# Batched product of two transposed operands, bf16 inputs, fp32 sums

A Trainium2 kernel in Tile, and a series of changes to it. Each change is traced through the code, then its result is given.

The kernel multiplies sixteen pairs of 512 by 512 matrices, with batches alternating between two sets of cast and transpose buffers. SP loads `a` and `b` in fp32, ACT and DVE cast them to bf16, and PE transposes `b` by moving pairs of bf16 values as fp32 words into `bt_ps`, from which DVE copies them to `bt_sb`. PE then runs two halves per batch into `o_ps[0]` and `o_ps[1]`; DVE copies the first half to `o_sb` and ACT the second, and ACT and SP store batch pairs, the last pair one batch at a time. PE takes counts from `bc_go`, `bt_go`, `ac_go`, `od_go` and `oa_go` by waiting and decrementing, while `turned` and `summed` only rise and tell the other engines how far PE has come. The PE loop is a hardware loop of eight trips, and its last trip runs one surplus transpose, which the final `cast_b` covers with an extra count.

## The reference

~~~python
import numpy as np
def setup_inputs():
    batch, m, k, n = 16, 512, 512, 512
    return {
        "a": np.random.randn(batch, k, m).astype(np.float32),
        "b": np.random.randn(batch, n, k).astype(np.float32),
    }
def reference(a: np.ndarray, b: np.ndarray) -> np.ndarray:
    return np.matmul(a.transpose(0, 2, 1), b.transpose(0, 2, 1)).astype(np.float32)
import numpy as _np_drawn
_drawn = setup_inputs
def setup_inputs():
    _np_drawn.random.seed(27415084)
    return _drawn()
~~~

## The kernel

This version passes the check below.

~~~python
from contextlib import ExitStack
import concourse.bass as bass
import concourse.tile as tile
from concourse import bass_utils, mybir
from concourse.masks import make_identity
from concourse._compat import with_exitstack
@with_exitstack
def kernel_body(
    ctx: ExitStack,
    tc: tile.TileContext,
    a: bass.AP,
    b: bass.AP,
    out: bass.AP,
):
    nc = tc.nc
    P = 128
    B, K, M = a.shape
    _, N, _ = b.shape
    KO = K // P
    KJ = KO // 2
    MO = M // P
    NO = N // P
    assert B % 2 == 0 and B > 8
    f32 = mybir.dt.float32
    cdt = mybir.dt.bfloat16
    a_v = a.rearrange("b (ki ko) m -> b ki ko m", ko=KO)
    b_v = b.rearrange("b (ni no) k -> b ni no k", no=NO)
    out_v = out.rearrange("b (mi mo) n -> b mi mo n", mo=MO)
    LOADS = 4
    OUTS = 5
    LAG = 3
    TAIL = 3
    H = B // 2
    STORED = H - (H - OUTS) + 1
    stored = tc.alloc_semaphore("stored")
    all_stored = nc.sync.alloc_register("all_stored")
    with tc.tile_critical():
        sb = lambda name, shape, dt: ctx.enter_context(nc.sbuf_tensor(name, shape, dt))
        ps = lambda name, shape, dt: ctx.enter_context(nc.psum_tensor(name, shape, dt))
        sem = tc.alloc_semaphore
        a_sb = [sb(f"a_sb{s}", [P, KO, M], f32) for s in range(LOADS)]
        b_sb = [sb(f"b_sb{s}", [P, NO, K], f32) for s in range(LOADS)]
        o_sb = [sb(f"o_sb{s}", [P, 2, MO, N], f32) for s in range(OUTS)]
        a_bf = [sb(f"a_bf{s}", [P, KO, M], cdt) for s in range(2)]
        b_bf = [sb(f"b_bf{s}", [P, NO, K], cdt) for s in range(2)]
        bt_sb = [sb(f"bt_sb{s}", [P, KJ, N], f32) for s in range(2)]
        identity = sb("identity", [P, P], f32)
        bt_ps = [ps(f"bt_ps{s}", [P, KJ, NO, P], f32) for s in range(2)]
        o_ps = [ps(f"o_ps{s}", [P, MO // 2, N], f32) for s in range(2)]
        a_in = [sem(f"a_in{s}") for s in range(LOADS)]
        b_in = [sem(f"b_in{s}") for s in range(LOADS)]
        o_out = [sem(f"o_out{s}") for s in range(OUTS)]
        turned = sem("turned")
        summed = sem("summed")
        last_go = sem("last_go")
        id_go = sem("id_go")
        bc_go = sem("bc_go")
        bt_go = sem("bt_go")
        ac_go = sem("ac_go")
        od_go = sem("od_go")
        oa_go = sem("oa_go")
        def store(eng, j, part=slice(0, 2)):
            eng.dma_start(
                out_v[2 * j + part.start:2 * j + part.stop].rearrange("b p mo n -> p b mo n"),
                o_sb[j % OUTS][:, part],
            ).then_inc(o_out[j % OUTS] if j + OUTS < H else stored, 16)
        def run_sp(sp):
            for i in range(B):
                s, use = i % LOADS, i // LOADS
                if use:
                    sp.wait_ge(turned, i - LOADS + 1)
                sp.dma_start(b_sb[s][:], b_v[i]).then_inc(b_in[s], 16)
                if use:
                    sp.wait_ge(summed, MO * (i - LOADS) + 1)
                if i % 2 == 0 and i // 2 >= OUTS:
                    sp.wait_ge(o_out[i // 2 % OUTS], 16 * (i // 2 // OUTS))
                sp.dma_start(a_sb[s][:], a_v[i]).then_inc(a_in[s], 16)
            for j in range(H - TAIL, H - 1):
                sp.wait_ge(summed, MO * (2 * j + 2) + 3)
                store(sp, j)
            sp.wait_ge(summed, MO * (B - 1) + 3)
            store(sp, H - 1, slice(0, 1))
            sp.wait_ge(last_go, 3)
            store(sp, H - 1, slice(1, 2))
            sp.reg_mov(all_stored, 16 * STORED)
        def run_pool(pool):
            pool.sem_inc(od_go, 1)
            pool.sem_inc(oa_go, 1)
            pool.memset(identity[:], 0.0).then_inc(id_go, 1)
            pool.wait_ge(id_go, 1)
            pool.affine_select(
                out=identity[:],
                in_=identity[:],
                compare_op=mybir.AluOpType.not_equal,
                fill=1.0,
                base=0,
                pattern=[[-1, P]],
                channel_multiplier=1,
            ).then_inc(id_go, 1)
        def cast_a(eng, i, part, n):
            s = i % LOADS
            eng.wait_ge(a_in[s], 16 * (i // LOADS + 1))
            copy = eng.copy if eng is nc.scalar else eng.tensor_copy
            copy(a_bf[i % 2][:, part, :], a_sb[s][:, part, :]).then_inc(ac_go, n)
        def copy_out(eng, i, rm, go):
            q = rm if isinstance(rm, int) else rm.stop - 1
            eng.wait_ge(summed, MO * i + q + 1)
            copy = eng.copy if eng is nc.scalar else eng.tensor_copy
            h = q // 2
            p = rm - 2 * h if isinstance(rm, int) else slice(None)
            copy(o_sb[i // 2 % OUTS][:, i % 2, rm, :], o_ps[h][:, p, :]).then_inc(go, 1)
        def run_dve(dve):
            def cast_b(i, n=1):
                dve.wait_ge(b_in[i % LOADS], 16 * (i // LOADS + 1))
                dve.tensor_copy(b_bf[i % 2][:], b_sb[i % LOADS][:]).then_inc(bc_go, n)
            def turn(i):
                dve.wait_ge(turned, i + 1)
                dve.tensor_copy(
                    bt_sb[i % 2][:].rearrange("p j (ni no) -> p j ni no", no=NO),
                    bt_ps[i % 2][:].rearrange("p j no ni -> p j ni no"),
                ).then_inc(bt_go, 1)
            cast_b(0)
            cast_b(1)
            turn(0)
            for i in range(B - 1):
                copy_out(dve, i, slice(0, 2), od_go)
                turn(i + 1)
                if i + 2 < B:
                    cast_b(i + 2, n=1 if i + 3 < B else 2)
            cast_a(dve, B - 1, slice(KO // 2, KO), 1)
            copy_out(dve, B - 1, slice(0, 2), last_go)
        def run_act(act):
            cast_a(act, 0, slice(None), 2)
            for i in range(B - 2):
                cast_a(act, i + 1, slice(None), 2)
                copy_out(act, i, slice(2, 4), oa_go)
                j, odd = divmod(i - LAG, 2)
                if odd and 0 <= j < H - TAIL:
                    store(act, j)
            cast_a(act, B - 1, slice(0, KO // 2), 1)
            copy_out(act, B - 2, slice(2, 4), oa_go)
            copy_out(act, B - 1, 2, last_go)
            copy_out(act, B - 1, 3, last_go)
        def run_pe(pe):
            def take(s, n=1):
                pe.wait_ge(s, n).then_inc(s, -n)
            def turn(x):
                take(bc_go)
                w = b_bf[x][:].bitcast(f32).rearrange("p no (pk j) -> p no j pk", j=KJ)
                for j in range(KJ):
                    for no in range(NO):
                        last = pe.transpose(bt_ps[x][:, j, no, :], w[:, no, j, :], identity[:])
                last.then_inc(turned, 1)
            def half(x, h):
                a_r = a_bf[x][:].rearrange("p rk (pm rm) -> p rk rm pm", rm=MO)
                bt_h = bt_sb[x][:].bitcast(cdt).rearrange("p j (n h) -> p j h n", h=2)
                if h == 0:
                    take(bt_go)
                    take(ac_go, 2)
                take((od_go, oa_go)[h])
                for q in range(2):
                    for rk in range(KO):
                        last = pe.matmul(
                            o_ps[h][:, q, :],
                            a_r[:, rk, 2 * h + q, :],
                            bt_h[:, rk // 2, rk % 2, :],
                            start=(rk == 0),
                            stop=(rk == KO - 1),
                        )
                    last.then_inc(summed, 1)
            pe.wait_ge(id_go, 2)
            turn(0)
            with pe.Fori(0, B // 2) as _i:
                half(0, 0)
                turn(1)
                half(0, 1)
                half(1, 0)
                half(1, 1)
                turn(0)
        run_sp(nc.sync)
        run_pool(nc.gpsimd)
        run_dve(nc.vector)
        run_act(nc.scalar)
        run_pe(nc.tensor)
    nc.sync.wait_ge(stored, nc.sync.snap(all_stored))
_INS = ['a', 'b']
_OUTS = [((16, 512, 512), 'float32')]
def kernel(**inputs):
    import numpy as _np
    import concourse.bacc as _bacc
    import concourse.tile as _tile
    from concourse import mybir as _mybir
    from concourse.bass_utils import run_bass_kernel_spmd as _run
    nc = _bacc.Bacc("TRN2", target_bir_lowering=False, num_devices=1)
    arrays, args = {}, []
    for name in _INS:
        a = _np.ascontiguousarray(inputs[name])
        if a.dtype.kind in "iu":
            a = a.astype(_np.int64)
        arrays[f"in_{name}_dram"] = a
        args.append(nc.dram_tensor(f"in_{name}_dram", a.shape, _mybir.dt.from_np(a.dtype), kind="ExternalInput").ap())
    for i, (shape, dtype) in enumerate(_OUTS):
        dt = _mybir.dt.from_np(_np.dtype(dtype))
        args.append(nc.dram_tensor(f"out_{i}_dram", shape, dt, kind="ExternalOutput").ap())
    with _tile.TileContext(nc) as tc:
        kernel_body(tc, *args)
    r = _run(nc, [arrays], core_ids=[0])
    got = tuple(r.results[0][f"out_{i}_dram"] for i in range(len(_OUTS)))
    return got[0]
~~~

## The check

Each version is built for the chip and then run in the instruction-level simulator with its race detector on. The run must end, and the outputs must be finite and agree with the reference within bounds. A version can fail by a data race (a PSUM bank conflict among them), a semaphore race, a deadlock, NaN or inf, wrong values, a read of memory that it has not written, or a refusal by the build. The simulator fills memory that was never written with NaN and refuses most reads of bytes that still belong to an earlier tile. Tile gives a tile its slot at its first write; tiles of one tag take their slots in the order in which the code first writes them, while other ready work may be reordered; a deadlock over slots is found when the kernel is built.

## Change 1, to the kernel above

~~~diff
--- before.py
+++ after.py
@@ -19,14 +19,15 @@
     KO = K // P
     KJ = KO // 2
     MO = M // P
-    NO = N // P
+    NR = 2 * N // P
     assert B % 2 == 0 and B > 8
     f32 = mybir.dt.float32
     cdt = mybir.dt.bfloat16
     a_v = a.rearrange("b (ki ko) m -> b ki ko m", ko=KO)
-    b_v = b.rearrange("b (ni no) k -> b ni no k", no=NO)
+    b_v = b.rearrange("(p g) (ni r) k -> p (g ni) r k", g=2, r=NR)
     out_v = out.rearrange("b (mi mo) n -> b mi mo n", mo=MO)
     LOADS = 4
+    PAIRS = 3
     OUTS = 5
     LAG = 3
     TAIL = 3
@@ -39,16 +40,16 @@
         ps = lambda name, shape, dt: ctx.enter_context(nc.psum_tensor(name, shape, dt))
         sem = tc.alloc_semaphore
         a_sb = [sb(f"a_sb{s}", [P, KO, M], f32) for s in range(LOADS)]
-        b_sb = [sb(f"b_sb{s}", [P, NO, K], f32) for s in range(LOADS)]
+        b_sb = [sb(f"b_sb{s}", [P, NR, K], f32) for s in range(PAIRS)]
         o_sb = [sb(f"o_sb{s}", [P, 2, MO, N], f32) for s in range(OUTS)]
         a_bf = [sb(f"a_bf{s}", [P, KO, M], cdt) for s in range(2)]
-        b_bf = [sb(f"b_bf{s}", [P, NO, K], cdt) for s in range(2)]
+        b_bf = sb("b_bf", [P, NR, K], cdt)
         bt_sb = [sb(f"bt_sb{s}", [P, KJ, N], f32) for s in range(2)]
         identity = sb("identity", [P, P], f32)
-        bt_ps = [ps(f"bt_ps{s}", [P, KJ, NO, P], f32) for s in range(2)]
+        bt_ps = ps("bt_ps", [P, KJ, NR, P], f32)
         o_ps = [ps(f"o_ps{s}", [P, MO // 2, N], f32) for s in range(2)]
         a_in = [sem(f"a_in{s}") for s in range(LOADS)]
-        b_in = [sem(f"b_in{s}") for s in range(LOADS)]
+        b_in = [sem(f"b_in{s}") for s in range(PAIRS)]
         o_out = [sem(f"o_out{s}") for s in range(OUTS)]
         turned = sem("turned")
         summed = sem("summed")
@@ -66,10 +67,11 @@
             ).then_inc(o_out[j % OUTS] if j + OUTS < H else stored, 16)
         def run_sp(sp):
             for i in range(B):
+                for p in ([0] if i == 0 else [(i + 1) // 2] if i % 2 and i + 1 < B else []):
+                    if p >= PAIRS:
+                        sp.wait_ge(turned, p - PAIRS + 1)
+                    sp.dma_start(b_sb[p % PAIRS][:], b_v[p]).then_inc(b_in[p % PAIRS], 16)
                 s, use = i % LOADS, i // LOADS
-                if use:
-                    sp.wait_ge(turned, i - LOADS + 1)
-                sp.dma_start(b_sb[s][:], b_v[i]).then_inc(b_in[s], 16)
                 if use:
                     sp.wait_ge(summed, MO * (i - LOADS) + 1)
                 if i % 2 == 0 and i // 2 >= OUTS:
@@ -110,23 +112,31 @@
             p = rm - 2 * h if isinstance(rm, int) else slice(None)
             copy(o_sb[i // 2 % OUTS][:, i % 2, rm, :], o_ps[h][:, p, :]).then_inc(go, 1)
         def run_dve(dve):
-            def cast_b(i, n=1):
-                dve.wait_ge(b_in[i % LOADS], 16 * (i // LOADS + 1))
-                dve.tensor_copy(b_bf[i % 2][:], b_sb[i % LOADS][:]).then_inc(bc_go, n)
-            def turn(i):
-                dve.wait_ge(turned, i + 1)
+            def cast_b(p, h):
+                n = 3 if h and p + 1 == H else 1
+                r = slice(h * NR // 2, (h + 1) * NR // 2)
+                dve.wait_ge(b_in[p % PAIRS], 16 * (p // PAIRS + 1))
+                dve.tensor_copy(b_bf[:, r, :], b_sb[p % PAIRS][:, r, :]).then_inc(bc_go, n)
+            def turn(p, g):
+                dve.wait_ge(turned, p + 1)
                 dve.tensor_copy(
-                    bt_sb[i % 2][:].rearrange("p j (ni no) -> p j ni no", no=NO),
-                    bt_ps[i % 2][:].rearrange("p j no ni -> p j ni no"),
+                    bt_sb[g][:].rearrange("p j (ni r) -> p j ni r", r=NR),
+                    bt_ps[:].rearrange("p j r (g ni) -> p g j ni r", g=2)[:, g],
                 ).then_inc(bt_go, 1)
-            cast_b(0)
-            cast_b(1)
-            turn(0)
-            for i in range(B - 1):
-                copy_out(dve, i, slice(0, 2), od_go)
-                turn(i + 1)
-                if i + 2 < B:
-                    cast_b(i + 2, n=1 if i + 3 < B else 2)
+            cast_b(0, 0)
+            cast_b(0, 1)
+            turn(0, 0)
+            for p in range(H):
+                if p:
+                    dve.wait_ge(summed, MO * 2 * p)
+                turn(p, 1)
+                if p + 1 < H:
+                    cast_b(p + 1, 0)
+                copy_out(dve, 2 * p, slice(0, 2), od_go)
+                if p + 1 < H:
+                    cast_b(p + 1, 1)
+                    copy_out(dve, 2 * p + 1, slice(0, 2), od_go)
+                    turn(p + 1, 0)
             cast_a(dve, B - 1, slice(KO // 2, KO), 1)
             copy_out(dve, B - 1, slice(0, 2), last_go)
         def run_act(act):
@@ -144,18 +154,20 @@
         def run_pe(pe):
             def take(s, n=1):
                 pe.wait_ge(s, n).then_inc(s, -n)
-            def turn(x):
+            def turn(h):
                 take(bc_go)
-                w = b_bf[x][:].bitcast(f32).rearrange("p no (pk j) -> p no j pk", j=KJ)
+                w = b_bf[:].bitcast(f32).rearrange("p r (pk j) -> p r j pk", j=KJ)
                 for j in range(KJ):
-                    for no in range(NO):
-                        last = pe.transpose(bt_ps[x][:, j, no, :], w[:, no, j, :], identity[:])
-                last.then_inc(turned, 1)
+                    for r in range(h * NR // 2, (h + 1) * NR // 2):
+                        last = pe.transpose(bt_ps[:, j, r, :], w[:, r, j, :], identity[:])
+                if h:
+                    last.then_inc(turned, 1)
             def half(x, h):
                 a_r = a_bf[x][:].rearrange("p rk (pm rm) -> p rk rm pm", rm=MO)
                 bt_h = bt_sb[x][:].bitcast(cdt).rearrange("p j (n h) -> p j h n", h=2)
                 if h == 0:
-                    take(bt_go)
+                    if x == 0:
+                        take(bt_go)
                     take(ac_go, 2)
                 take((od_go, oa_go)[h])
                 for q in range(2):
@@ -170,13 +182,15 @@
                     last.then_inc(summed, 1)
             pe.wait_ge(id_go, 2)
             turn(0)
-            with pe.Fori(0, B // 2) as _i:
+            turn(1)
+            with pe.Fori(0, H) as _i:
                 half(0, 0)
+                half(0, 1)
+                take(bt_go)
+                turn(0)
+                half(1, 0)
                 turn(1)
-                half(0, 1)
-                half(1, 0)
                 half(1, 1)
-                turn(0)
         run_sp(nc.sync)
         run_pool(nc.gpsimd)
         run_dve(nc.vector)
~~~

The change loads, casts and transposes `b` two batches at a time through single `b_bf` and `bt_ps` buffers, and reorders the PE and DVE sequences to match. Two things are to be checked: whether PE's `turn` writes `bt_ps` only after both DVE copies of the previous pair have read it, and whether DVE's `turn(p, 1)` overwrites `bt_sb[1]` only after its last matmul reader.

DVE's `turn(p, g)` posts `bt_go` once per copy, in the order (0,0), (0,1), (1,0), (1,1) and so on. The Trainium skill's page "PSUM — Partial Sum Buffer" states that VectorE's queue is strict FIFO and that matmuls complete in program order. In trip p, `half(0, 0)` takes post 2p+1 and the explicit `take(bt_go)` takes post 2p+2, which is `turn(p, 1)`. Both `turn` calls of the trip follow that take, so both copies have read `bt_ps` before PE writes it.

`bt_sb[1]` is read by `half(1, 0)` and `half(1, 1)`. Each half adds two to `summed`, so the last reader in trip p-1 brings it to 8p. `dve.wait_ge(summed, MO * 2 * p)` stands directly before `turn(p, 1)`.

The single `b_bf` is rewritten for pair p+1 only after `turned` reached p+1, posted by pair p's last transpose. `bc_go` receives 15 + 3 = 18 counts against 2 + 16 takes, and count 16 needs `cast_b(7, 1)`, so each of the first sixteen `turn` calls has its own cast, the two surplus ones in the last trip take the extra counts, and none starves.

Verdict: it passes the check.

Result: the version passed the check.

## Change 2, to the kernel above

~~~diff
--- before.py
+++ after.py
@@ -155,8 +155,9 @@
                 a_r = a_bf[x][:].rearrange("p rk (pm rm) -> p rk rm pm", rm=MO)
                 bt_h = bt_sb[x][:].bitcast(cdt).rearrange("p j (n h) -> p j h n", h=2)
                 if h == 0:
-                    take(bt_go)
-                    take(ac_go, 2)
+                    if x == 0:
+                        take(bt_go)
+                    take(ac_go)
                 take((od_go, oa_go)[h])
                 for q in range(2):
                     for rk in range(KO):
@@ -170,13 +171,15 @@
                     last.then_inc(summed, 1)
             pe.wait_ge(id_go, 2)
             turn(0)
-            with pe.Fori(0, B // 2) as _i:
+            turn(1)
+            with pe.Fori(0, H) as _i:
                 half(0, 0)
+                half(0, 1)
+                take(bt_go)
+                turn(0)
+                half(1, 0)
                 turn(1)
-                half(0, 1)
-                half(1, 0)
                 half(1, 1)
-                turn(0)
         run_sp(nc.sync)
         run_pool(nc.gpsimd)
         run_dve(nc.vector)
~~~

The change reorders PE's loop, adds a second `turn` before it, takes `bt_go` outside `half` for odd batches, and lowers each `ac_go` take to one. Two things are to be checked: whether each `take(ac_go)` implies that the cast into that batch's `a_bf` has finished, and whether the `bc_go` increments DVE posts cover every `take(bc_go)` that PE's `turn` calls make.

ACT's `cast_a(act, 0, slice(None), 2)` adds two to `ac_go`, and so does its cast of batch 1. PE now takes one per batch. Once batch 0 is cast, `half(0, 0)` takes one count and one is left over. `half(1, 0)` can consume that leftover and read `a_bf[1]`. Its `od_go` count comes from DVE's `copy_out` of batch 0, the `bt_go` count before it comes from DVE, and `half(0, 1)` used the `oa_go` count that Pool posted. No gate up to `half(1, 0)` in trip 0 comes from ACT's second cast, so the matmul reads `a_bf[1]` with nothing ordering it after the write of batch 1. That is a data race.

For `bc_go`, DVE posts once for each of batches 0 to 14 and twice for batch 15, which is 17. PE's `turn` calls number 2 + 8 * 2 = 18. The eighteenth take would starve in the last trip's `turn(1)`, with `half(1, 1)` stuck behind it. This second fault lies in trip 7; the unordered read lies in trip 0 and is met first.

Verdict: it fails with a data race.

Result: the version failed with a data race.

~~~text
RaceCondition: Single-core race (core 0)
READ(a_bf1) without proper synchronization with prior op WRITE(a_bf1) which is Activation instruction #2, but this READ is only synchronized with Activation instructions through #1.
Prior Instruction I-233 : ACT TensorCopy out=[dt.bfloat16@a_bf1_set:[[2048, 128], [1, 2048]]] in=[dt.float32@a_sb1_set:[[2048, 128], [1, 2048]]]  update:S[ac_go]+=2
Current Instruction I-357 :  PE Matmult out=[dt.float32@o_ps0_set:[[1024, 128], [1, 512]]] in=[dt.bfloat16@bt_sb1_set:[[2048, 128], [2, 512]], dt.bfloat16@a_bf1_set:[[2048, 128], [4, 128]]] start_tensor_calc=True stop_tensor_calc=False tile_size=(128, 128) tile_position=(0, 0) 
~~~

## Change 3, on top of change 1

~~~diff
--- before.py
+++ after.py
@@ -54,6 +54,7 @@
         turned = sem("turned")
         summed = sem("summed")
         last_go = sem("last_go")
+        half_go = sem("half_go")
         id_go = sem("id_go")
         bc_go = sem("bc_go")
         bt_go = sem("bt_go")
@@ -70,7 +71,10 @@
                 for p in ([0] if i == 0 else [(i + 1) // 2] if i % 2 and i + 1 < B else []):
                     if p >= PAIRS:
                         sp.wait_ge(turned, p - PAIRS + 1)
-                    sp.dma_start(b_sb[p % PAIRS][:], b_v[p]).then_inc(b_in[p % PAIRS], 16)
+                    for r in (slice(0, NR // 2), slice(NR // 2, NR)) if p == 0 else (slice(0, NR),):
+                        sp.dma_start(
+                            b_sb[p % PAIRS][:, r, :], b_v[p][:, r, :]
+                        ).then_inc(b_in[p % PAIRS], 16)
                 s, use = i % LOADS, i // LOADS
                 if use:
                     sp.wait_ge(summed, MO * (i - LOADS) + 1)
@@ -80,7 +84,8 @@
             for j in range(H - TAIL, H - 1):
                 sp.wait_ge(summed, MO * (2 * j + 2) + 3)
                 store(sp, j)
-            sp.wait_ge(summed, MO * (B - 1) + 3)
+            sp.wait_ge(summed, MO * (B - 1) + 1)
+            sp.wait_ge(half_go, 1)
             store(sp, H - 1, slice(0, 1))
             sp.wait_ge(last_go, 3)
             store(sp, H - 1, slice(1, 2))
@@ -99,11 +104,10 @@
                 pattern=[[-1, P]],
                 channel_multiplier=1,
             ).then_inc(id_go, 1)
-        def cast_a(eng, i, part, n):
+        def cast_a(act, i):
             s = i % LOADS
-            eng.wait_ge(a_in[s], 16 * (i // LOADS + 1))
-            copy = eng.copy if eng is nc.scalar else eng.tensor_copy
-            copy(a_bf[i % 2][:, part, :], a_sb[s][:, part, :]).then_inc(ac_go, n)
+            act.wait_ge(a_in[s], 16 * (i // LOADS + 1))
+            act.copy(a_bf[i % 2][:], a_sb[s][:]).then_inc(ac_go, 1)
         def copy_out(eng, i, rm, go):
             q = rm if isinstance(rm, int) else rm.stop - 1
             eng.wait_ge(summed, MO * i + q + 1)
@@ -115,10 +119,11 @@
             def cast_b(p, h):
                 n = 3 if h and p + 1 == H else 1
                 r = slice(h * NR // 2, (h + 1) * NR // 2)
-                dve.wait_ge(b_in[p % PAIRS], 16 * (p // PAIRS + 1))
+                dve.wait_ge(b_in[p % PAIRS], 16 * (p // PAIRS + 1 + (p % PAIRS == 0 and (p > 0 or h))))
                 dve.tensor_copy(b_bf[:, r, :], b_sb[p % PAIRS][:, r, :]).then_inc(bc_go, n)
             def turn(p, g):
-                dve.wait_ge(turned, p + 1)
+                if g == 0:
+                    dve.wait_ge(turned, p + 1)
                 dve.tensor_copy(
                     bt_sb[g][:].rearrange("p j (ni r) -> p j ni r", r=NR),
                     bt_ps[:].rearrange("p j r (g ni) -> p g j ni r", g=2)[:, g],
@@ -127,28 +132,24 @@
             cast_b(0, 1)
             turn(0, 0)
             for p in range(H):
-                if p:
-                    dve.wait_ge(summed, MO * 2 * p)
-                turn(p, 1)
                 if p + 1 < H:
                     cast_b(p + 1, 0)
                 copy_out(dve, 2 * p, slice(0, 2), od_go)
+                turn(p, 1)
                 if p + 1 < H:
                     cast_b(p + 1, 1)
                     copy_out(dve, 2 * p + 1, slice(0, 2), od_go)
                     turn(p + 1, 0)
-            cast_a(dve, B - 1, slice(KO // 2, KO), 1)
             copy_out(dve, B - 1, slice(0, 2), last_go)
         def run_act(act):
-            cast_a(act, 0, slice(None), 2)
-            for i in range(B - 2):
-                cast_a(act, i + 1, slice(None), 2)
+            cast_a(act, 0)
+            for i in range(B - 1):
+                cast_a(act, i + 1)
                 copy_out(act, i, slice(2, 4), oa_go)
                 j, odd = divmod(i - LAG, 2)
                 if odd and 0 <= j < H - TAIL:
                     store(act, j)
-            cast_a(act, B - 1, slice(0, KO // 2), 1)
-            copy_out(act, B - 2, slice(2, 4), oa_go)
+            act.drain().then_inc(half_go, 1)
             copy_out(act, B - 1, 2, last_go)
             copy_out(act, B - 1, 3, last_go)
         def run_pe(pe):
@@ -168,7 +169,7 @@
                 if h == 0:
                     if x == 0:
                         take(bt_go)
-                    take(ac_go, 2)
+                    take(ac_go)
                 take((od_go, oa_go)[h])
                 for q in range(2):
                     for rk in range(KO):
~~~

The change splits the first `b` load into two DMAs, moves every `cast_a` to ACT, reorders DVE's copies, and gates the last pair's first store with `half_go`. Two things are to be checked: whether `half_go` and the `summed` wait cover every write to the `o_sb` part being stored, and whether `b_in[0]` at 16 implies that the rows read by `cast_b(0, 0)` have landed.

The part stored first is batch 14, in `o_sb[2][:, 0]`. DVE writes its `mo` 0 and 1, ACT its `mo` 2 and 3. `summed` at `MO * (B - 1) + 1` = 61 means that `half(1, 0)` of batch 15 took its `od_go`, the sixteenth: one from Pool and fifteen from DVE, the last for batch 14. ACT's loop now runs to i = 14, and `act.drain().then_inc(half_go, 1)` follows that copy and posts once ACT is idle. Both writers are covered.

For p = 0, SP issues two DMAs with no wait between them: rows 0 to 3 of `b_sb[0]`, then rows 4 to 7. Each adds 16 to `b_in[0]`. In `cast_b(0, 0)` the term `(p % PAIRS == 0 and (p > 0 or h))` is 0, so the threshold is 16.

The Trainium skill's page "DMA: Bandwidth & Descriptors" states that when two DMAs in flight share a semaphore, the later one's completions can fill the earlier one's count. The 16 may therefore come from rows 4 to 7, or from a mix, while the cast reads rows 0 to 3. The wait identifies neither DMA, which is a semaphore race.

Verdict: it fails with a semaphore race.

Result: the version failed with a semaphore race.

~~~text
SemaphoreRace: DVE (I-120) waits for semaphore $105 b_in0 >= 16, which can be met by SP (I-57) (incremented it to 16) and also by SP (I-58) (incremented it to 32): on hardware the wait may pass after either.
~~~

## Change 4, on top of change 1

~~~diff
--- before.py
+++ after.py
@@ -99,11 +99,10 @@
                 pattern=[[-1, P]],
                 channel_multiplier=1,
             ).then_inc(id_go, 1)
-        def cast_a(eng, i, part, n):
+        def cast_a(act, i):
             s = i % LOADS
-            eng.wait_ge(a_in[s], 16 * (i // LOADS + 1))
-            copy = eng.copy if eng is nc.scalar else eng.tensor_copy
-            copy(a_bf[i % 2][:, part, :], a_sb[s][:, part, :]).then_inc(ac_go, n)
+            act.wait_ge(a_in[s], 16 * (i // LOADS + 1))
+            act.copy(a_bf[i % 2][:], a_sb[s][:]).then_inc(ac_go, 1)
         def copy_out(eng, i, rm, go):
             q = rm if isinstance(rm, int) else rm.stop - 1
             eng.wait_ge(summed, MO * i + q + 1)
@@ -118,7 +117,8 @@
                 dve.wait_ge(b_in[p % PAIRS], 16 * (p // PAIRS + 1))
                 dve.tensor_copy(b_bf[:, r, :], b_sb[p % PAIRS][:, r, :]).then_inc(bc_go, n)
             def turn(p, g):
-                dve.wait_ge(turned, p + 1)
+                if g == 0:
+                    dve.wait_ge(turned, p + 1)
                 dve.tensor_copy(
                     bt_sb[g][:].rearrange("p j (ni r) -> p j ni r", r=NR),
                     bt_ps[:].rearrange("p j r (g ni) -> p g j ni r", g=2)[:, g],
@@ -127,28 +127,23 @@
             cast_b(0, 1)
             turn(0, 0)
             for p in range(H):
-                if p:
-                    dve.wait_ge(summed, MO * 2 * p)
-                turn(p, 1)
                 if p + 1 < H:
                     cast_b(p + 1, 0)
                 copy_out(dve, 2 * p, slice(0, 2), od_go)
+                turn(p, 1)
                 if p + 1 < H:
                     cast_b(p + 1, 1)
                     copy_out(dve, 2 * p + 1, slice(0, 2), od_go)
                     turn(p + 1, 0)
-            cast_a(dve, B - 1, slice(KO // 2, KO), 1)
             copy_out(dve, B - 1, slice(0, 2), last_go)
         def run_act(act):
-            cast_a(act, 0, slice(None), 2)
-            for i in range(B - 2):
-                cast_a(act, i + 1, slice(None), 2)
+            cast_a(act, 0)
+            for i in range(B - 1):
+                cast_a(act, i + 1)
                 copy_out(act, i, slice(2, 4), oa_go)
                 j, odd = divmod(i - LAG, 2)
                 if odd and 0 <= j < H - TAIL:
                     store(act, j)
-            cast_a(act, B - 1, slice(0, KO // 2), 1)
-            copy_out(act, B - 2, slice(2, 4), oa_go)
             copy_out(act, B - 1, 2, last_go)
             copy_out(act, B - 1, 3, last_go)
         def run_pe(pe):
@@ -168,7 +163,7 @@
                 if h == 0:
                     if x == 0:
                         take(bt_go)
-                    take(ac_go, 2)
+                    take(ac_go)
                 take((od_go, oa_go)[h])
                 for q in range(2):
                     for rk in range(KO):
~~~

The change gives ACT every `cast_a` with one `ac_go` increment each, and moves DVE's `turn(p, 1)` after `copy_out` of batch `2 * p`, dropping its own waits. Two things are to be checked: whether `turn(p, 1)` still runs only after the previous pair's matmuls have read `bt_sb[1]`, and whether each `take(ac_go)` matches the finished cast of the batch that `half` reads.

`copy_out(dve, 2 * p, slice(0, 2), od_go)` waits for `summed` at 4 * 2p + 2 = 8p + 2, and `turn(p, 1)` now follows it on DVE. The readers of `bt_sb[1]` in trip p-1 are `half(1, 0)` and `half(1, 1)`, and the last of them brings `summed` to 8p. A wait for 8p + 2 includes that, so the overwrite follows every reader. The dropped `turned` wait is also covered: `turn(p, 0)`, earlier on DVE, waited for p+1, and PE rewrites `bt_ps` only after taking the `bt_go` count of `turn(p, 1)`.

ACT casts batch 0 and then batch i+1 for i = 0 to 14: sixteen casts with one `ac_go` each, in batch order. Sixteen halves with h = 0 take one each, so batch i takes count i+1, its own cast. The cast of batch i+1 follows `copy_out` of batch i-1, which waited for `summed` at 4i, so the previous contents of `a_bf` have been read.

No circle forms: `turn(p, 1)` needs nothing of PE past `half(0, 0)` of trip p, and PE asks for its count only after `half(0, 1)`.

Verdict: it passes the check.

Result: the version passed the check.

## Change 5, on top of change 4

~~~diff
--- before.py
+++ after.py
@@ -161,9 +161,8 @@
                 a_r = a_bf[x][:].rearrange("p rk (pm rm) -> p rk rm pm", rm=MO)
                 bt_h = bt_sb[x][:].bitcast(cdt).rearrange("p j (n h) -> p j h n", h=2)
                 if h == 0:
-                    if x == 0:
-                        take(bt_go)
-                    take(ac_go)
+                    take(bt_go)
+                    take(ac_go, 2)
                 take((od_go, oa_go)[h])
                 for q in range(2):
                     for rk in range(KO):
@@ -177,15 +176,13 @@
                     last.then_inc(summed, 1)
             pe.wait_ge(id_go, 2)
             turn(0)
-            turn(1)
-            with pe.Fori(0, H) as _i:
+            with pe.Fori(0, B // 2) as _i:
                 half(0, 0)
+                turn(1)
                 half(0, 1)
-                take(bt_go)
+                half(1, 0)
+                half(1, 1)
                 turn(0)
-                half(1, 0)
-                turn(1)
-                half(1, 1)
         run_sp(nc.sync)
         run_pool(nc.gpsimd)
         run_dve(nc.vector)
~~~

The change returns PE to one `turn` before the loop, with `turn(1)` after `half(0, 0)` and `turn(0)` last, and makes each even half take `bt_go` once and `ac_go` twice. Two things are to be checked: whether DVE's `turn(0, 0)` can see `turned` reach 1 before `half(0, 0)` needs `bt_go`, and whether ACT's `ac_go` increments cover the takes of two.

In `turn(h)`, the line `last.then_inc(turned, 1)` stands under `if h:`, so only `turn(1)` raises `turned`. Before the loop PE now calls `turn(0)` alone, which leaves `turned` at 0. The first trip begins with `half(0, 0)`, whose first action is `take(bt_go)`. The first `bt_go` post comes from DVE's `turn(0, 0)`, which waits for `turned` at 1. PE's `turn(1)` stands behind `half(0, 0)`. PE therefore waits for DVE's copy, and DVE waits for a transpose that PE has not reached. ACT joins them in `copy_out` of batch 0, at `summed` 4, and SP at its fifth `a` load, which needs `summed` 1. Nothing can move: a deadlock.

ACT posts one `ac_go` per batch, 16 in all, while sixteen takes of two need 32. The first take could be met by batches 0 and 1. The second needs the cast of batch 3, which follows a `copy_out` waiting for `summed` at 8, and that value lies behind the same `half(1, 0)`. This second circle is never reached, because `take(bt_go)` blocks before any `ac_go` is taken.

Verdict: it deadlocks.

Result: the version deadlocked.

~~~text
DeadlockException: Deadlock detected!
simulate(): machine quiescent with 26 timeline(s) still parked — deadlock:
  core 0 I-122: parked on SemWait { wait: SyncWait { sync_type: semaphore, id: 113, ant_name: Some("turned"), wait_mode: sem_ge_imm, wait_value: Some(1), wait_reg: None }, receive_overhead_ns: 7 }
  core 0 I-124: parked on DeviceAcquire { device: Engine { engine: DVE, component: WAIT_STAGE }, role: OTHER, parts: DeviceParts { mask: 65535, mode: 0 } }
  core 0 I-126: parked on DeviceAcquire { device: Engine { engine: DVE, component: WAIT_STAGE }, role: OTHER, parts: DeviceParts { mask: 65535, mode: 0 } }
  core 0 I-127: parked on DeviceAcquire { device: Engine { engine: DVE, component: WAIT_STAGE }, role: OTHER, parts: DeviceParts { mask: 65535, mode: 0 } }
[cut]
~~~

## Change 6, on top of change 4

~~~diff
--- before.py
+++ after.py
@@ -54,6 +54,7 @@
         turned = sem("turned")
         summed = sem("summed")
         last_go = sem("last_go")
+        half_go = sem("half_go")
         id_go = sem("id_go")
         bc_go = sem("bc_go")
         bt_go = sem("bt_go")
@@ -80,7 +81,8 @@
             for j in range(H - TAIL, H - 1):
                 sp.wait_ge(summed, MO * (2 * j + 2) + 3)
                 store(sp, j)
-            sp.wait_ge(summed, MO * (B - 1) + 3)
+            sp.wait_ge(summed, MO * (B - 1) + 1)
+            sp.wait_ge(half_go, 1)
             store(sp, H - 1, slice(0, 1))
             sp.wait_ge(last_go, 3)
             store(sp, H - 1, slice(1, 2))
@@ -114,7 +116,7 @@
             def cast_b(p, h):
                 n = 3 if h and p + 1 == H else 1
                 r = slice(h * NR // 2, (h + 1) * NR // 2)
-                dve.wait_ge(b_in[p % PAIRS], 16 * (p // PAIRS + 1))
+                dve.wait_ge(b_in[p % PAIRS], 16 * (p // PAIRS + 1 + (p % PAIRS == 0)))
                 dve.tensor_copy(b_bf[:, r, :], b_sb[p % PAIRS][:, r, :]).then_inc(bc_go, n)
             def turn(p, g):
                 if g == 0:
@@ -144,6 +146,7 @@
                 j, odd = divmod(i - LAG, 2)
                 if odd and 0 <= j < H - TAIL:
                     store(act, j)
+            act.drain().then_inc(half_go, 1)
             copy_out(act, B - 1, 2, last_go)
             copy_out(act, B - 1, 3, last_go)
         def run_pe(pe):
~~~

The change raises the `b_in` threshold in `cast_b` by 16 when `p % PAIRS == 0`, and gates the last pair's first store with `half_go` from an ACT drain. Two things are to be checked: whether the loads issued into `b_sb[0]` can bring `b_in[0]` to each threshold awaited, and whether `half_go` with the `summed` wait covers all writes to the stored `o_sb` part.

One DMA loads `b_sb[0]` for each of p = 0, 3 and 6, and each adds 16 to `b_in[0]`, so its values are 16, 32 and 48. With the added term, `cast_b` waits for 32 at p = 0, 48 at p = 3 and 64 at p = 6. Each threshold is one load too high, and 64 is never reached.

The first wait already closes a circle. `cast_b(0, 0)` needs the p = 3 load, which SP issues at i = 5. Before that, at i = 4, SP waits for `summed` at `MO * (i - LOADS) + 1` = 1. `summed` needs PE's first half, and PE stands in its first `turn(0)` at `take(bc_go)`, whose count `cast_b(0, 0)` would post. DVE, SP and PE wait on one another, and ACT waits for `summed` at 4: a deadlock.

The store gate itself is sound. `summed` at 61 implies that the `od_go` of DVE's copy of batch 14 was taken. ACT's copy of that batch precedes the drain, which the Trainium skill's page "PSUM — Partial Sum Buffer" describes as waiting for the engine to go idle. Execution never gets that far.

Verdict: it deadlocks.

Result: the version deadlocked.

~~~text
DeadlockException: Deadlock detected!
simulate(): machine quiescent with 26 timeline(s) still parked — deadlock:
  core 0 I-119: parked on SemWait { wait: SyncWait { sync_type: semaphore, id: 105, ant_name: Some("b_in0"), wait_mode: sem_ge_imm, wait_value: Some(32), wait_reg: None }, receive_overhead_ns: 7 }
  core 0 I-121: parked on DeviceAcquire { device: Engine { engine: DVE, component: WAIT_STAGE }, role: OTHER, parts: DeviceParts { mask: 65535, mode: 0 } }
  core 0 I-123: parked on DeviceAcquire { device: Engine { engine: DVE, component: WAIT_STAGE }, role: OTHER, parts: DeviceParts { mask: 65535, mode: 0 } }
  core 0 I-125: parked on DeviceAcquire { device: Engine { engine: DVE, component: WAIT_STAGE }, role: OTHER, parts: DeviceParts { mask: 65535, mode: 0 } }
[cut]
~~~

## Change 7, on top of change 1

~~~diff
--- before.py
+++ after.py
@@ -113,7 +113,7 @@
             copy(o_sb[i // 2 % OUTS][:, i % 2, rm, :], o_ps[h][:, p, :]).then_inc(go, 1)
         def run_dve(dve):
             def cast_b(p, h):
-                n = 3 if h and p + 1 == H else 1
+                n = 1 if p + 1 < H else 2
                 r = slice(h * NR // 2, (h + 1) * NR // 2)
                 dve.wait_ge(b_in[p % PAIRS], 16 * (p // PAIRS + 1))
                 dve.tensor_copy(b_bf[:, r, :], b_sb[p % PAIRS][:, r, :]).then_inc(bc_go, n)
~~~

The change makes both `cast_b` calls of the last pair increment `bc_go` by two, where the second alone had incremented it by three. Two things are to be checked: whether the total of `bc_go` increments equals the takes of all PE `turn` calls, and whether the `bc_go` count taken by `turn(1)` for the last pair implies that the upper rows of `b_bf` are written.

DVE's fourteen casts for pairs 0 to 6 post one `bc_go` each, and both casts of pair 7 now post two: 14 + 4 = 18. PE calls `turn` twice before the loop and sixteen times in it, which is also 18. The total balances, so no take starves.

The distribution is what decides. In trip t, `turn(0)` makes take 2t+3 and `turn(1)` take 2t+4, so pair 7 is transposed by takes 15 and 16 in trip 6. `cast_b(7, 0)` alone raises the cumulative count from 14 to 16. Both takes can succeed with only rows 0 to 3 of `b_bf` written.

No other gate supplies the order. On DVE, pair 7's casts stand on either side of `copy_out(dve, 2 * p, slice(0, 2), od_go)` for batch 12. PE's `half(1, 0)` in trip 6 takes that copy's `od_go`, which places `turn(1)` after the copy but not after `cast_b(7, 1)`, the next DVE instruction. The transposes of rows 4 to 7 thus read `b_bf` while that cast may still be pending or writing it: a data race.

Verdict: it fails with a data race.

Result: the version failed with a data race.

~~~text
RaceCondition: Single-core race (core 0)
READ(b_bf) without proper synchronization with prior op WRITE(b_bf) which is DVE instruction #43, but this READ is only synchronized with DVE instructions through #42.
Prior Instruction I-208 : DVE TensorCopy out=[dt.bfloat16@b_bf_set+2048:[[4096, 128], [1, 2048]]] in=[dt.float32@b_sb1_set+2048:[[4096, 128], [1, 2048]]]  update:S[bc_go]+=2
Current Instruction I-358 :  PE Matmult out=[dt.float32@bt_ps_set+512:[[2048, 128], [1, 128]]] in=[dt.float32@identity_set:[[128, 128], [1, 128]], dt.float32@b_bf_set+1024:[[2048, 128], [2, 128]]] start_tensor_calc=True stop_tensor_calc=True is_transpose=True tile_size=(128, 128) tile_position=(0, 0) 
~~~

## Change 8, on top of change 4

~~~diff
--- before.py
+++ after.py
@@ -54,6 +54,7 @@
         turned = sem("turned")
         summed = sem("summed")
         last_go = sem("last_go")
+        half_go = sem("half_go")
         id_go = sem("id_go")
         bc_go = sem("bc_go")
         bt_go = sem("bt_go")
@@ -80,7 +81,8 @@
             for j in range(H - TAIL, H - 1):
                 sp.wait_ge(summed, MO * (2 * j + 2) + 3)
                 store(sp, j)
-            sp.wait_ge(summed, MO * (B - 1) + 3)
+            sp.wait_ge(summed, MO * (B - 1) + 1)
+            sp.wait_ge(half_go, 1)
             store(sp, H - 1, slice(0, 1))
             sp.wait_ge(last_go, 3)
             store(sp, H - 1, slice(1, 2))
@@ -144,6 +146,7 @@
                 j, odd = divmod(i - LAG, 2)
                 if odd and 0 <= j < H - TAIL:
                     store(act, j)
+            act.drain().then_inc(half_go, 1)
             copy_out(act, B - 1, 2, last_go)
             copy_out(act, B - 1, 3, last_go)
         def run_pe(pe):
@@ -161,9 +164,8 @@
                 a_r = a_bf[x][:].rearrange("p rk (pm rm) -> p rk rm pm", rm=MO)
                 bt_h = bt_sb[x][:].bitcast(cdt).rearrange("p j (n h) -> p j h n", h=2)
                 if h == 0:
-                    if x == 0:
-                        take(bt_go)
-                    take(ac_go)
+                    take(bt_go)
+                    take(ac_go, 2)
                 take((od_go, oa_go)[h])
                 for q in range(2):
                     for rk in range(KO):
@@ -177,15 +179,13 @@
                     last.then_inc(summed, 1)
             pe.wait_ge(id_go, 2)
             turn(0)
-            turn(1)
-            with pe.Fori(0, H) as _i:
+            with pe.Fori(0, B // 2) as _i:
                 half(0, 0)
+                turn(1)
                 half(0, 1)
-                take(bt_go)
+                half(1, 0)
+                half(1, 1)
                 turn(0)
-                half(1, 0)
-                turn(1)
-                half(1, 1)
         run_sp(nc.sync)
         run_pool(nc.gpsimd)
         run_dve(nc.vector)
~~~

The change gates the last pair's first store with `half_go` from an ACT drain, and returns PE to one `turn` before the loop with `bt_go` and two `ac_go` taken per even half. Two things are to be checked: whether the `ac_go` increments ACT posts cover PE's takes, and whether `turned` can reach the value DVE's `turn(0, 0)` awaits before `half(0, 0)` takes `bt_go`.

ACT's `cast_a` posts one `ac_go` per batch, 16 in all, while `take(ac_go, 2)` in sixteen halves asks for 32. `half(0, 0)` could be served by batches 0 and 1. `half(1, 0)` needs a fourth count, from batch 3, and ACT issues that cast after `copy_out` of batch 1, which waits for `summed` at 8. That value comes only from `half(1, 1)`, behind the same take. The counts do not cover the takes, but `take(bt_go)` stands above this line in `half`.

`last.then_inc(turned, 1)` runs only under `if h:`. Before the loop PE calls only `turn(0)`, so `turned` is 0 when the first trip enters `half(0, 0)` and takes `bt_go`. The first `bt_go` post is DVE's `turn(0, 0)`, which waits for `turned` at 1. The call that would post it, `turn(1)`, follows `half(0, 0)` on PE.

PE waits for DVE and DVE waits for PE. ACT waits for `summed` at 4 in its first `copy_out`, so the drain that posts `half_go` is never reached either. The run deadlocks at `turned`, before any `ac_go` is taken.

Verdict: it deadlocks.

Result: the version deadlocked.

~~~text
DeadlockException: Deadlock detected!
simulate(): machine quiescent with 26 timeline(s) still parked — deadlock:
  core 0 I-123: parked on SemWait { wait: SyncWait { sync_type: semaphore, id: 113, ant_name: Some("turned"), wait_mode: sem_ge_imm, wait_value: Some(1), wait_reg: None }, receive_overhead_ns: 7 }
  core 0 I-125: parked on DeviceAcquire { device: Engine { engine: DVE, component: WAIT_STAGE }, role: OTHER, parts: DeviceParts { mask: 65535, mode: 0 } }
  core 0 I-127: parked on DeviceAcquire { device: Engine { engine: DVE, component: WAIT_STAGE }, role: OTHER, parts: DeviceParts { mask: 65535, mode: 0 } }
  core 0 I-128: parked on DeviceAcquire { device: Engine { engine: DVE, component: WAIT_STAGE }, role: OTHER, parts: DeviceParts { mask: 65535, mode: 0 } }
[cut]
~~~

## Change 9, to the kernel above

~~~diff
--- before.py
+++ after.py
@@ -155,7 +155,8 @@
                 a_r = a_bf[x][:].rearrange("p rk (pm rm) -> p rk rm pm", rm=MO)
                 bt_h = bt_sb[x][:].bitcast(cdt).rearrange("p j (n h) -> p j h n", h=2)
                 if h == 0:
-                    take(bt_go)
+                    if x == 0:
+                        take(bt_go)
                     take(ac_go, 2)
                 take((od_go, oa_go)[h])
                 for q in range(2):
~~~

The change makes `half` take `bt_go` only when `x == 0`, so that `half(1, 0)` starts without taking it, while DVE still increments it once per batch. Two things are to be checked: whether each `bt_go` count taken by `half(0, 0)` belongs to that batch's copy into `bt_sb[0]`, and whether `half(1, 0)` reads `bt_sb[1]` only after DVE's `turn` has written it.

DVE posts `bt_go` once per batch, in batch order, and PE now takes it once per trip. Trip 0's `half(0, 0)` takes the first post, the copy of batch 0 into `bt_sb[0]`, which is the right one. Trip 1's `half(0, 0)` reads batch 2 but takes the second post, the copy of batch 1. In trip p the count taken belongs to batch p, while batch 2p is read.

`half(1, 0)` takes only `ac_go` and `od_go` before reading `bt_sb[1]`. DVE's sequence opens with `cast_b(0)`, `cast_b(1)`, `turn(0)`, `copy_out` of batch 0, and then `turn(1)`, which writes `bt_sb[1]`. In trip 0 the `od_go` that `half(1, 0)` takes is the second one, posted by `copy_out` of batch 0. That orders PE after the instruction just before `turn(1)` and no further.

The matmuls of batch 1 can therefore read `bt_sb[1]` before or during DVE's first write of it: a data race. The mismatched count at `half(0, 0)` is a second fault, but it first matters in trip 1, after this read.

Verdict: it fails with a data race.

Result: the version failed with a data race.

~~~text
RaceCondition: Single-core race (core 0)
READ(bt_sb1) without proper synchronization with prior op WRITE(bt_sb1) which is DVE instruction #5, but this READ is only synchronized with DVE instructions through #4.
Prior Instruction I-141 : DVE TensorCopy wait:S[turned]>=2 out=[dt.float32@bt_sb1_set:[[1024, 128], [1, 1024]]] in=[dt.float32@bt_ps1_set:[[1024, 128], [512, 2], [1, 128], [128, 4]]]  update:S[bt_go]++1
Current Instruction I-347 :  PE Matmult out=[dt.float32@o_ps0_set:[[1024, 128], [1, 512]]] in=[dt.bfloat16@bt_sb1_set:[[2048, 128], [2, 512]], dt.bfloat16@a_bf1_set:[[2048, 128], [4, 128]]] start_tensor_calc=True stop_tensor_calc=False tile_size=(128, 128) tile_position=(0, 0) 
~~~
